# A change to a kernel

A Trainium2 kernel in raw Bass. Each change is traced through the code before it is run; then its result is given, and at the end why.

## The inputs

From the reference program:

~~~python
D_MODEL = 1024
BATCH = 1
SEQ = 256
DEPTH = 2
CHUNK = 64
N_A = DEPTH // 2
N_B = DEPTH - N_A
EPS = 1e-6
POOL_WINDOWS = (2, 4, 8, 16)
N_POOL = len(POOL_WINDOWS)
POOL_GD = D_MODEL // N_POOL
N_HEADS = 8
QK_NOPE = 128
QK_ROPE = 64
V_DIM = 128
Q_RANK = 384
KV_RANK = 256
ROPE_THETA = 10000.0
ATTN_SCALE = 1.0 / math.sqrt(QK_NOPE + QK_ROPE)
Q_BLOCK = 128
N_GROUPS = 4
EXPERTS_PER_GROUP = 8
N_EXPERTS = N_GROUPS * EXPERTS_PER_GROUP
TOP_K = 2
D_EXPERT = 512
ROW_BLOCK = 256
RMS_EPS = 1e-6
D_FF = 2816
DA_HEADS = 4
DA_HEAD_DIM = 64
DA_V_DIM = 2 * DA_HEAD_DIM
DA_WIDTH = DA_HEADS * DA_V_DIM
ML_HEADS = 4
ML_QK_DIM = 64
ML_V_DIM = 128
ML_WIDTH = ML_HEADS * ML_V_DIM
ML_CONV = 4
ML_QK_COLS = 2 * ML_HEADS * ML_QK_DIM
MIX_WIDTH = DA_WIDTH + ML_WIDTH
COLS = (DA_HEADS * 2 * DA_HEAD_DIM, DA_HEADS * 2 * DA_HEAD_DIM, DA_WIDTH,
        ML_QK_COLS, ML_WIDTH, ML_WIDTH, 2 * ML_HEADS)
SPLIT_IDX = tuple(int(s) for s in np.cumsum(COLS)[:-1])
def setup_inputs(seed=0):
    out = dict(first_inputs(seed))
    for name, value in second_inputs(seed + 1).items():
        if name != "x":
            out[name + "_2"] = value
    return out
def setup_inputs(seed=0):
    import zlib
    import numpy as np
    out = dict(_drawn_inputs(seed))
    spreads = {}
    factors = {'kv_norm': 5.195, 'q_norm': 8.0, 'router_group_b': 5.728, 'ml_conv_b_2': 7.256}
    for name, (base, spread) in spreads.items():
        noise = np.random.default_rng([zlib.crc32(name.encode()), seed]).standard_normal(out[name].shape)
        drawn = base * np.exp(spread * noise) if base else spread * noise
        out[name] = __import__('jax').numpy.asarray(drawn.astype(out[name].dtype))
    for name, factor in factors.items():
        out[name] = (out[name] * factor).astype(out[name].dtype)
    return out
~~~

## The kernel

This version passes the check below. Parts that the changes do not touch are left out, as marked.

~~~python
import math
from contextlib import ExitStack
import numpy as np
import concourse.bass as bass
from concourse import mybir
F32 = mybir.dt.float32
F32R = mybir.dt.float32r
U32 = mybir.dt.uint32
ALU = mybir.AluOpType
ACT = mybir.ActivationFunctionType
AX = mybir.AxisListType
EPS = 1e-6
# ... lines 13 to 53 left out
class Own:
    def __init__(self, sem):
        self.sem, self.n = sem, 0
    def up(self):
        self.n += 1
        return self.sem
# ... lines 60 to 114 left out
def build(nc, W):
    with ExitStack() as ctx:
        top = [(nc.sbuf_base + 63) // 64 * 64]
        place = {}
        def sb(name, shape, dt=F32, at=None):
            size = int(np.prod(shape[1:])) * 4
# ... lines 121 to 124 left out
            return nc.alloc_sbuf_tensor_at(name, shape, dt, offset=off)
        def sem(name):
            return ctx.enter_context(nc.semaphore(name))
# ... lines 128 to 132 left out
        VE = sb("VE", [128, NVEC])
        RB = sb("RB", [128, 3, 1024])
        RR = sb("RR", [128, 72])
        JK = sb("JK", [128, 1024])
        SM = sb("SM", [128, 512])
        MH = sb("MH", [128, 16])
        WK = sb("WK", [128, 13440])
        IX = sb("IX", [128, 32], U32)
        FLAG = sb("FLAG", [128, 2], U32)
        SPLIT = sb("SPLIT", [128, HOME, 2, 2048], F32R, at=place["RING"])
        HTH = sb("HTH", [128, 2, 8, 128], F32R, at=place["HT"])
        HTL = sb("HTL", [128, 2, 8, 128], F32R, at=place["XS"])
        WR = sb("WR", [128, 13440], F32R, at=place["WK"])
        HFH = sb("HFH", [128, 22, 256], F32R, at=place["WK"])
        HFL = sb("HFL", [128, 22, 256], F32R, at=place["WK"] + 22 * 1024)
        GWH = sb("GWH", [128, 64], F32R)
        GWL = sb("GWL", [128, 64], F32R)
        PS = ctx.enter_context(nc.psum_tensor("PS", [128, 8, 512], F32))
        s_x_in = [sem("s_x_in0"), sem("s_x_in1")]
        s_ve, s_cs = sem("s_ve"), sem("s_cs")
        s_first, s_row, s_lam_in = sem("s_first"), [sem("s_row0"), sem("s_row1")], [sem("s_lam_in0"), sem("s_lam_in1")]
        s_slot = [sem(f"s_slot{i}") for i in range(NS)]
        s_out = sem("s_out")
        s_v, s_p = sem("s_v"), sem("s_p")
        s_sq, s_rs, s_xsa, s_xsd, s_x = (sem(n) for n in ("s_sq", "s_rs", "s_xsa", "s_xsd", "s_x"))
        s_mh = sem("s_mh")
        s_psq, s_prs, s_pt = sem("s_psq"), sem("s_prs"), sem("s_pt")
        s_tp, s_hth, s_htl = sem("s_tp"), sem("s_hth"), sem("s_htl")
        s_hi, s_lo, s_unit = sem("s_hi"), sem("s_lo"), sem("s_unit")
        s_pg, s_pht, s_po = sem("s_pg"), sem("s_pht"), sem("s_po")
        (s_hd, s_hc, s_lg, s_lt, s_lb, s_nm, s_sg, s_dd, s_ee, s_pick, s_cnt, s_most, s_S, s_G, s_flag) = (
            sem(n) for n in ("s_hd", "s_hc", "s_lg", "s_lt", "s_lb", "s_nm", "s_sg", "s_dd", "s_ee", "s_pick", "s_cnt",
                             "s_most", "s_S", "s_G", "s_flag"))
        (s_ga, s_xe, s_gate, s_up, s_silu, s_hg, s_grt, s_gt, s_ht, s_he, s_dn, s_ya, s_yd, s_cb, s_cx) = (
            sem(n) for n in ("s_ga", "s_xe", "s_gate", "s_up", "s_silu", "s_hg", "s_grt", "s_gt", "s_ht", "s_he", "s_dn",
                             "s_ya", "s_yd", "s_cb", "s_cx"))
        o_ld = [[sem(f"o_ld{l}{k}") for k in range(2)] for l in range(2)]
        o_up, o_silu, o_hf, o_dn, o_x = ([sem(f"{n}{l}") for l in range(2)] for n in ("o_up", "o_silu", "o_hf", "o_dn", "o_x"))
        (s_kh, s_kl, s_lsq, s_lrs, s_latv, s_lata, s_latp, s_mo) = (
            sem(n) for n in ("s_kh", "s_kl", "s_lsq", "s_lrs", "s_latv", "s_lata", "s_latp", "s_mo"))
        (s_tq, s_sw, s_qr, s_sc, s_pm, s_mx, s_ex, s_pw, s_pt3, s_ptc, s_pv, s_oh, s_ol) = (
            sem(n) for n in ("s_tq", "s_sw", "s_qr", "s_sc", "s_pm", "s_mx", "s_ex", "s_pw", "s_pt3", "s_ptc", "s_pv", "s_oh",
                             "s_ol"))
        s_ev, s_gs, s_hv, s_hfh, s_hfl, s_half = (sem(n) for n in ("s_ev", "s_gs", "s_hv", "s_hfh", "s_hfl", "s_half"))
        (s_r0, s_gr, s_vr, s_vt, s_gv, s_gx, s_gp, s_gwh, s_gwl, s_mq, s_mc, s_dv, s_mrc, s_mp1, s_mw, s_yd0, s_ysq, s_yrs, s_ydn,
         s_yt, s_qkc, s_mv1, s_cov, s_cos, s_mvc, s_so, s_unc, s_mdm, s_mmin, s_mxe, s_mqk, s_mem, s_mce,
         s_ms, s_ym, s_nsq, s_nrs, s_ymn) = (
            sem(n) for n in ("s_r0", "s_gr", "s_vr", "s_vt", "s_gv", "s_gx", "s_gp", "s_gwh", "s_gwl", "s_mq", "s_mc", "s_dv", "s_mrc", "s_mp1", "s_mw", "s_yd0",
                             "s_ysq", "s_yrs", "s_ydn", "s_yt", "s_qkc", "s_mv1", "s_cov", "s_cos", "s_mvc", "s_so", "s_unc",
                             "s_mdm", "s_mmin", "s_mxe", "s_mqk", "s_mem", "s_mce", "s_ms", "s_ym", "s_nsq", "s_nrs", "s_ymn"))
        slabs = slabs_of(W)
        RINGS = ring_of()
        def cs(name, p=128):
            o, w = CST[name]
            return CS[0:p, o:o + w]
        def ve(name):
            o, w = VEC[name]
            return VE[:, o:o + w]
        def row_of(name):
            o, w = ROWS[name]
            return W["rows"][0:1, o:o + w].to_broadcast([128, w])
        def slot_view(s):
            return RING[:, s, :] if s < HOME else WK[:, 13440 - SLOT:13440]
        def slab(name):
            return slot_view(RINGS[name][0])
        def landed(name):
            return s_slot[RINGS[name][0]], RINGS[name][1]
        def freed(name):
            if name == "pm":
                return s_pg, 8
            if name == "pool_w":
                return s_po, 8
# ... lines 205 to 208 left out
            if name[0] == "down":
                return s_dn, 33 * name[1] + name[2] + name[3] + 1
# ... lines 211 to 213 left out
        mo = Area()
        w = [0]
        def al(n, of=None):
# ... lines 217 to 219 left out
        mo.S = al(2048).rearrange("p (b n) -> p b n", b=2)
        mo.G = al(2048).rearrange("p (b n) -> p b n", b=2)
        mo.XE = al(2048).rearrange("p (k c n) -> p k c n", k=2, c=8)
        mo.GT = al(512).rearrange("p (k n) -> p k n", k=2)
        mo.HG = al(512).rearrange("p (k n) -> p k n", k=4)
        mo.HE = al(256).rearrange("p (k n) -> p k n", k=2)
        mo.Y = al(1024)
        mo.L = al(72).rearrange("p (b n) -> p b n", b=2)
        mo.G8, mo.M8, mo.V8, mo.E8 = (al(16).rearrange("p (b n) -> p b n", b=2) for _ in range(4))
        mo.T4 = al(64).rearrange("p (b g e) -> p b g e", b=2, g=4)
        mo.OH = al(8).rearrange("p (b n) -> p b n", b=2)
        mo.IG = al(2)
        mo.IE = al(4).rearrange("p (b n) -> p b n", b=2)
        mo.NM, mo.SG, mo.GP, mo.DD, mo.EE, mo.W1, mo.W2 = (al(2) for _ in range(7))
        mo.A1, mo.A2, mo.A, mo.GM, mo.PO = (al(64).rearrange("p (b n) -> p b n", b=2) for _ in range(5))
        assert w[0] <= 13440 - SLOT, w[0]
        mo.LT = SM[0:36, 256:512]
        mo.GO = SM[:, 128:192].rearrange("p (b n) -> p b n", b=2)
        mo.BUF = [WK[:, 6144 * k:6144 * k + 6144] for k in range(2)]
        mo.HFO = WK[:, 12288:12800].rearrange("p (f n) -> p f n", f=2)
        mo.GS = JK[:, 0:512].rearrange("p (f n) -> p f n", f=2)
# ... lines 241 to 302 left out
        def load_slab(sp, name):
# ... lines 304 to 306 left out
            width = slabs[name].shape[1]
            dst = RING[:, s, 2048:2048 + width] if name[0] == "unit" else slot_view(s)[:, 0:width]
            sp.dma_start(dst, slabs[name]).then_inc(s_slot[s], 16)
        def overflow_loads(sp, l):
            sp.wait_ge(s_cb, 32 * l + 32)
            sp.wait_ge(s_ya, 8 * l + 8)
# ... lines 313 to 324 left out
            sp.wait_ge(o_dn[l], 64)
            sp.wait_ge(o_silu[l], 128)
            sp.wait_ge(o_x[l], 64)
        def sync_program(sp):
            xsrc = W["x"].rearrange("(b p) n -> p b n", p=128)
            for b in range(2):
                sp.dma_start(X[:, b, :], xsrc[:, b, :]).then_inc(s_x_in[b], 16)
            sp.dma_start(VE[:, :], W["vec"]).then_inc(s_ve, 16)
            sp.dma_start(CS[:, :], W["cst"]).then_inc(s_cs, 16)
            for stage in STAGES:
                for i, name in enumerate(slabs_in(stage)):
                    s = RINGS[name][0]
                    if s == HOME and i < NS and stage == "moe1":
                        sp.wait_ge(s_unit, UNIT["ffn00"])
                    load_slab(sp, name)
                if stage == "pool":
                    for n, dst in (("pool_b", RB[:, 0, :]), ("pool_scale", RB[:, 1, :]), ("r0", RR[:, 0:36]),
                                   ("r1", RR[:, 36:72]), ("final", RB[:, 2, :])):
                        sp.dma_start(dst, row_of(n)).then_inc(s_first, 16)
                if stage[:3] == "moe":
                    l = int(stage[3])
                    sp.wait_ge(s_flag, l + 1)
                    over = sp.value_load(FLAG[0:1, l:l + 1], min_val=0, max_val=1)
                    with sp.If(over > 0):
                        overflow_loads(sp, l)
            for b in range(2):
                sp.wait_ge(s_x, 2 * 10 + b + 1)
                sp.dma_start(W["out"][128 * b:128 * b + 128, :], X[:, b, :]).then_inc(s_out, 16)
            sp.wait_ge(s_unit, UNITS)
            sp.wait_ge(s_psq, 12)
            sp.wait_ge(s_out, 32)
        def pool_program(po):
            own = Own(s_p)
            def inverse_rms(out, ss, n, after, times, done):
                q = times ** -2.0
                po.wait_ge(*after)
                po.tensor_scalar(out, ss, q / n, q * EPS, ALU.mult, ALU.add).then_inc(own.up(), 1)
                po.wait_ge(own.sem, own.n)
                po.tensor_tensor(out, out, MH[:, 0:out.shape[1]], ALU.pow).then_inc(done, 1)
            po.memset(MH[:, :], -0.5).then_inc(s_mh, 1)
            po.wait_ge(s_mh, 1)
            def norm(n, b):
                inverse_rms(SM[:, 2 + b:3 + b], SM[:, b:b + 1], 1024, (s_sq, 2 * n + b + 1), 1.0, s_rs)
            for n, stage in enumerate(STAGES[0:5]):
                for b in range(2):
                    norm(n, b)
                if stage == "mla":
                    for z, size in ((0, 256), (2, 384)):
                        inverse_rms(SM[:, 12 + z:14 + z], SM[:, 8 + z:10 + z], size, (s_lsq, z + 2), 1.0, s_lrs)
            for b in range(2):
                norm(5, b)
            for j, stage in enumerate(SECOND):
                if stage[:3] == "mix":
                    l = int(stage[3])
                    for h in range(4):
                        inverse_rms(mx.RSM[:, 2 * h:2 * h + 2], mx.SSM[:, 2 * h:2 * h + 2], 128,
                                    (s_nsq, 8 * l + 2 * h + 2), 1.0, s_nrs)
                    inverse_rms(mx.RSD, mx.SSD, 128, (s_ysq, 8 * l + 8), 1.0 - lam_init(l), s_yrs)
                for b in range(2):
                    inverse_rms(SM[:, 6 + b:7 + b], SM[:, 4 + b:5 + b], 1024, (s_psq, 2 * j + b + 1),
                                post_place(stage)[2], s_prs)
                    if j + 1 < len(SECOND):
                        norm(6 + j, b)
        def three(pe, out, left, right, start, stop):
            (lh, ll), (rh, rl) = left, right
            pe.matmul(out, ll, rh, start=start, stop=False)
            pe.matmul(out, lh, rl, start=False, stop=False)
            return pe.matmul(out, lh, rh, start=False, stop=stop)
        def pe_pool(pe):
            M = slab("pm")[:, 0:2048].rearrange("p (b g t) -> p b g t", b=2, g=4)
            PW = slab("pool_w")[:, 0:2048].rearrange("p (a d) -> p a d", a=8)
            def out(g):
                pe.wait_ge(s_pht, g + 1)
                for b in range(2):
                    o = PS[:, 4 + 2 * b + g // 2, (g % 2) * 256:(g % 2) * 256 + 256]
# ... lines 400 to 438 left out
        def pe_moe(pe, l):
# ... lines 440 to 478 left out
                pe.transpose(PS[:, 3, 128:256], mo.G[:, 1, g * 128:g * 128 + 128], ident).then_inc(s_grt, 1)
            def gate_up(e):
                g, i = divmod(e, 4)
                pb = e % 2
                if e >= 2:
                    pe.wait_ge(s_hg, 32 * l + e - 1)
                for z, name in enumerate(("gate", "up")):
                    pe.wait_ge(*landed((name, l, e)))
                    v = slab((name, l, e)).rearrange("p (c n) -> p c n", c=8)
                    for c in range(8):
                        if z == 0 and i == 0 and c % 4 == 0:
                            pe.wait_ge(s_xe, 16 * l + 2 * g + c // 4 + 1)
                        for q in range(4):
                            t = pe.matmul(PS[32 * q:32 * q + 32, pb, z * 128:z * 128 + 128],
                                          mo.XE[:, g % 2, c, 32 * i:32 * i + 32], v[:, c, 128 * q:128 * q + 128],
                                          start=c == 0, stop=c == 7)
                    t.then_inc(s_up if z else s_gate, 1)
            def down(e):
                g, i = divmod(e, 4)
                pb = e % 2
                pe.wait_ge(s_hg, 32 * l + e + 1)
                if i == 0:
                    pe.wait_ge(s_gt, 8 * l + g + 1)
                if e % 4 == 3 and e < 31:
                    pe.wait_ge(s_xe, 16 * l + 2 * g + 4)
                    pe.wait_ge(s_gt, 8 * l + g + 2)
                if e:
                    pe.wait_ge(s_he, 32 * l + e)
                pe.transpose(PS[:, 3, 0:128], mo.HG[:, 2 + pb, :], ident).then_inc(s_ht, 1)
                pe.wait_ge(s_he, 32 * l + e + 1)
                if i == 0 and g:
                    pe.wait_ge(s_ya, 8 * l + g)
                    pe.wait_ge(s_yd, 8 * l + g)
                m = 4 if e < 31 else 2
                for z in range(4 // m):
                    pe.wait_ge(*landed(("down", l, e, z)))
                    v = slab(("down", l, e, z))[:, 0:1024 * m].rearrange("p (c n) -> p c n", c=m)
                    for h in range(2):
                        for c in range(m):
                            f = m * z + c
                            t = pe.matmul(PS[32 * i:32 * i + 32, 4 + h, :], mo.HE[:, pb, 32 * f:32 * f + 32],
                                          v[:, c, 512 * h:512 * h + 512], start=f == 0, stop=f == 3)
                    t.then_inc(s_dn, 1)
            def combine(g):
                if g == 0:
                    pe.wait_ge(s_flag, l + 1)
                pe.wait_ge(s_ya, 8 * l + g + 1)
                pe.wait_ge(s_yd, 8 * l + g + 1)
                pe.wait_ge(s_gt, 8 * l + g + 1)
                for b in range(2):
                    for h in range(2):
                        if b:
                            pe.wait_ge(*added(l, g, 0, h))
                        elif g:
                            pe.wait_ge(*added(l, g - 1, 1, h))
                        pe.matmul(PS[:, 6 + h, :], mo.GT[:, g % 2, b * 128:b * 128 + 128],
                                  mo.Y[:, h * 512:h * 512 + 512], start=True, stop=True).then_inc(s_cb, 1)
            for e in range(33):
                if e < 32:
                    if e % 4 == 0:
                        gather(e // 4)
                    gate_up(e)
                    if e % 4 == 0:
                        gate_rows(e // 4)
                if e:
                    down(e - 1)
                    if (e - 1) % 4 == 0 and e > 1:
                        combine((e - 1) // 4 - 1)
            combine(7)
            over = pe.value_load(FLAG[0:1, l:l + 1], min_val=0, max_val=1)
            with pe.If(over > 0):
                pe_overflow(pe, l)
        def added(l, g, b, h):
            if g == 7 and h == 1:
                return s_x, 2 * (1 + 2 * l) + b + 1
            return s_cx, 30 * l + (4 * g + 2 * b + h + 1 if g < 7 else 29 + b)
        def pe_overflow(pe, l):
            pe.wait_ge(s_gt, 8 * l + 8)
            pe.wait_ge(s_ya, 8 * l + 8)
            pe.wait_ge(s_x, 2 * (1 + 2 * l) + 2)
            for i in range(64):
                e, hf = divmod(i, 2)
                k = i % 2
                wg, wu, wd = (mo.BUF[k][:, 2048 * z:2048 * z + 2048] for z in range(3))
                pe.wait_ge(o_ld[l][k], 48 * (i // 2 + 1))
                views = [z.rearrange("p (c n) -> p c n", c=8) for z in (wg, wu)]
                dv = wd.rearrange("p (c n) -> p c n", c=2)
                for f in range(2):
                    if i:
                        pe.wait_ge(o_hf[l], 2 * i + f - 1)
                    for z in range(2):
                        for c in range(8):
                            t = pe.matmul(PS[:, f, z * 256:z * 256 + 256], views[z][:, c, f * 128:f * 128 + 128],
                                          HT[:, c, :], start=c == 0, stop=c == 7)
                    t.then_inc(o_up[l], 1)
                pe.wait_ge(o_hf[l], 2 * i + 2)
                if e and hf == 0:
                    pe.wait_ge(o_x[l], 2 * e)
                for f in range(2):
                    for b in range(2):
                        for h in range(2):
                            t = pe.matmul(PS[:, 4 + 2 * b + h, :], mo.HFO[:, f, b * 128:b * 128 + 128],
                                          dv[:, f, h * 512:h * 512 + 512], start=f == 0 and hf == 0,
                                          stop=f == 1 and hf == 1)
                t.then_inc(o_dn[l], 1)
            pe.wait_ge(o_silu[l], 128)
            pe.wait_ge(o_x[l], 64)
        def pe_mla(pe):
# ... lines 587 to 688 left out
            def scores(h):
# ... lines 690 to 694 left out
                elif h == 0:
# ... lines 696 to 723 left out
            def out(s, blocks=(0, 1), half=None, done=None):
# ... lines 725 to 736 left out
                t.then_inc(s_unit if done is None else done, 1)
# ... lines 738 to 763 left out
            out(3, (0,), done=s_mo)
# ... lines 765 to 773 left out
        def pe_rows(pe, stage, b):
            j, u0 = SECOND.index(stage), UNIT[stage]
            for i in range(4):
# ... lines 777 to 788 left out
                elif i % 2:
# ... lines 790 to 792 left out
        def pe_ffn(pe, stage, after):
# ... lines 794 to 803 left out
            for fp in range(2, 11):
                for z in range(2):
# ... lines 806 to 808 left out
                    for fq in range(2):
# ... lines 810 to 820 left out
                        elif z:
                            t.then_inc(s_ev, 1)
            def down(k, blocks, done, before=None):
# ... lines 824 to 835 left out
                if done:
                    t.then_inc(done, 1)
# ... lines 838 to 843 left out
        def pe_mix(pe, stage, after):
# ... lines 845 to 966 left out
            def out(k, b, done=None, before=None):
# ... lines 968 to 977 left out
                if done:
                    t.then_inc(done, 1)
# ... lines 980 to 1051 left out
        def scalar_program(ac):
            junk = [None]
            def square(src, total, done, view=None):
                if junk[0]:
                    ac.wait_ge(*junk[0])
                n = int(np.prod(src.shape[1:]))
                dst = JK[:, 0:n] if view is None else view
                ac.activation(dst, src, ACT.Square, accum_out=total).then_inc(done[0], 1)
                junk[0] = done
            def hi(u):
                ac.wait_ge(*landed(("unit", u)))
                ac.activation(unit_part(u, 0), loaded(u), ACT.Copy).then_inc(s_hi, 1)
# ... lines 1064 to 1068 left out
            def norm(n, b):
# ... lines 1070 to 1072 left out
                ac.activation(XS[:, b, 0:512], X[:, b, 0:512], ACT.Copy, scale=SM[:, 2 + b:3 + b]).then_inc(s_xsa, 1)
            def halves(stage, b):
                base, gain = turn_base(stage) + 4 * b, ve(f"ng{stage[3]}{dict(ffn0=0, mix=2, ffn1=4)[stage[0:3] + stage[4:]]}")
                for c in range(8):
                    if c % 2 == 0:
                        ac.wait_ge(s_tp, base + c // 2 + 1)
                    ac.activation(HTH[:, b, c, :], PS[:, 4 + c // 2, (c % 2) * 128:(c % 2) * 128 + 128], ACT.Copy,
# ... lines 1080 to 1100 left out
            def next_rows(stage):
# ... lines 1102 to 1105 left out
                else:
# ... lines 1107 to 1109 left out
                    elif stage == "mix0":
# ... lines 1111 to 1120 left out
            def moe(l):
                n = 1 + 2 * l
                base = turn_base(f"moe{l}")
                gain = ve(f"ffn{l}")
                for b in range(2):
                    norm(n, b)
                if l == 0:
                    ac.wait_ge(s_ve, 16)
                    ac.wait_ge(s_cs, 16)
                for j in (1, 3):
                    ac.wait_ge(s_tp, base + j + 1)
                    for c in (2 * j, 2 * j + 1):
                        ac.activation(HT[:, c, :], PS[:, j, (c % 2) * 256:(c % 2) * 256 + 256], ACT.Copy,
                                      scale=gain[:, c:c + 1]).then_inc(s_hc, 1)
                ac.wait_ge(s_nm, l + 1)
                for b in range(2):
                    ac.activation(SM[:, 16 + 4 * b:20 + 4 * b], mo.L[:, b, 0:4], ACT.Exp, bias=mo.NM[:, b:b + 1],
                                  accum_out=mo.SG[:, b:b + 1]).then_inc(s_sg, 1)
                ac.wait_ge(s_dd, l + 1)
                ac.activation(mo.EE, mo.DD, ACT.Exp).then_inc(s_ee, 1)
                ac.wait_ge(s_mh, 1)
                ac.activation(SM[0:1, 200 + l:201 + l], MH[0:1, 0:1], ACT.Silu)
                for e in range(33):
                    if e < 32:
                        g, pb = e // 4, e % 2
                        ac.wait_ge(s_up, 32 * l + e + 1)
                        if e >= 2:
                            ac.wait_ge(s_hg, 32 * l + e - 1)
                        ac.activation(mo.HG[:, pb, :], PS[:, pb, 0:128], ACT.Silu).then_inc(s_silu, 1)
                        if e % 4 == 0:
                            ac.wait_ge(s_grt, 8 * l + g + 1)
                            if g >= 2:
                                ac.wait_ge(s_cb, 32 * l + 4 * (g - 2) + 4)
                            ac.activation(mo.GT[:, g % 2, :], PS[:, 3, 0:256], ACT.Copy).then_inc(s_gt, 1)
                        if e == 8 and l == 1:
                            next_rows("ffn00")
                    if e and (e - 1) % 4 == 3:
                        g = (e - 1) // 4
                        ac.wait_ge(s_dn, 33 * l + e + (1 if e == 32 else 0))
                        if g:
                            ac.wait_ge(s_cb, 32 * l + 4 * g)
                        ac.activation(mo.Y[:, 0:512], PS[:, 4, :], ACT.Copy).then_inc(s_ya, 1)
                ac.wait_ge(s_flag, l + 1)
                over = ac.value_load(FLAG[0:1, l:l + 1], min_val=0, max_val=1)
                with ac.If(over > 0):
                    ac.wait_ge(s_cb, 32 * l + 32)
                    ac.wait_ge(s_x, 2 * n + 2)
                    for i in range(64):
                        for f in range(2):
                            ac.wait_ge(o_up[l], 2 * i + f + 1)
                            if i:
                                ac.wait_ge(o_hf[l], 2 * i + f - 1)
                            ac.activation(mo.GS[:, f, :], PS[:, f, 0:256], ACT.Silu).then_inc(o_silu[l], 1)
                    ac.wait_ge(o_dn[l], 64)
                    ac.wait_ge(o_x[l], 64)
            def mla():
                n, base = 2, turn_base("mla")
                for u in range(3):
                    hi(u)
                for b in range(2):
                    norm(n, b)
                for j in range(4):
                    ac.wait_ge(s_tp, base + j + 1)
                    chunk = [(c, PS[:, j, (c % 2) * 256:(c % 2) * 256 + 256]) for c in (2 * j, 2 * j + 1)]
                    for gain, dst in ((ve("kv_in"), ml.HKH), (ve("attn"), HTH)):
                        for c, o in chunk:
                            if dst is HTH:
                                ac.activation(HTH[:, :, c, :], pair(o), ACT.Copy, scale=gain[:, c:c + 1]).then_inc(s_kh, 1)
                            else:
                                ac.activation(dst[:, c, :], o, ACT.Copy, scale=gain[:, c:c + 1]).then_inc(s_kh, 1)
                hi(3)
                hi(4)
                ac.wait_ge(s_unit, 1)
                for b in range(2):
                    square(PS[:, 4, b * 256:b * 256 + 256], SM[:, 8 + b:9 + b], (s_lsq, b + 1))
                ac.wait_ge(s_unit, 2)
                ac.activation(ml.TQ[:, 0, :], PS[:, 5, 0:256], ACT.Copy).then_inc(s_lata, 1)
                hi(5)
                ac.wait_ge(s_latp, 2)
                for c in range(2):
                    ac.activation(ml.CKH[:, c, :], PS[:, 0, 256 * c:256 * c + 256], ACT.Copy,
# ... lines 1202 to 1207 left out
                for c in range(3):
                    ac.activation(ml.CQH[:, c, :], PS[:, 1 + c // 2, (c % 2) * 256:(c % 2) * 256 + 256], ACT.Copy,
                                  scale=ve("q_norm")[:, c:c + 1]).then_inc(s_lata, 1)
                hi(7)
                for b in range(2):
                    for hf in range(2):
                        i = 2 * b + hf
                        ac.wait_ge(*((s_latp, 7 + i) if i < 3 else (s_unit, 6)))
                        ac.activation(ml.V[:, b, hf * 512:hf * 512 + 512], PS[:, 4 + i, :], ACT.Copy).then_inc(s_lata, 1)
                def q_nope(q):
                    for z in range(2):
                        h = 4 * q + 2 * z
                        ac.wait_ge(*((s_unit, 7 + 2 * q) if z else (s_latp, 10 + 2 * q)))
                        ac.activation(ml.QN[:, h:h + 2, :], PS[:, 4 + z, :].rearrange("p (h n) -> p h n", h=2),
                                      ACT.Copy).then_inc(s_lata, 1)
                def q_rope(r):
# ... lines 1224 to 1227 left out
                    elif r == 0:
                        ac.wait_ge(s_latv, 3)
                    ac.activation(ml.TQ[:, k, :], PS[:, 6 + k, 0:256], ACT.Copy).then_inc(s_tq, 1)
# ... lines 1231 to 1237 left out
                def turn(h):
# ... lines 1239 to 1241 left out
                    ac.activation(ml.PT[:, h % 2, :], PS[:, 2, 0:384], ACT.Copy).then_inc(s_ptc, 1)
                def values(h):
                    ac.wait_ge(s_pv, h + 1)
                    ac.activation(HTH[:, :, h, :], pair(PS[:, 3, 0:256]), ACT.Copy).then_inc(s_oh, 1)
# ... lines 1246 to 1267 left out
            def ffn(stage):
# ... lines 1269 to 1277 left out
                for b in range(2):
                    ac.wait_ge(s_vt, 2 * i + b + 1)
                    ac.activation(HFH[:, 0:4, b * 128:b * 128 + 128], PS[:, 2 * b, :].rearrange("p (f n) -> p f n", f=4),
                                  ACT.Copy).then_inc(s_hfh, 1)
                def gated(f):
# ... lines 1283 to 1288 left out
                    ac.activation(HFH[:, f, :], ff.VV[:, f % 2, :], ACT.Copy).then_inc(s_hfh, 1)
# ... lines 1290 to 1300 left out
            def mix(stage):
                l, j = int(stage[3]), SECOND.index(stage)
                u0 = UNIT[stage]
                def head(i):
# ... lines 1305 to 1307 left out
                    ac.activation(mx.TQ[:, i % 2, :], PS[:, HEAD_BANK[i % 4], 0:256], ACT.Copy).then_inc(s_tq, 1)
                def column(h):
                    ac.wait_ge(*((s_unit, u0 + 5 + h // 2) if h % 2 else (s_mc, 2 * l + h // 2 + 1)))
                    ac.activation(mx.QK[:, h, 3:259], PS[:, HEAD_BANK[h], 0:256], ACT.Copy).then_inc(s_qkc, 1)
# ... lines 1312 to 1319 left out
                def probs(h):
# ... lines 1321 to 1323 left out
                    for i, (a, z) in enumerate(((0, 128), (128, 384))):
                        ac.activation(mx.P[:, h % 2, 1, a:z], mx.P[:, h % 2, 1, a:z], ACT.Copy,
                                      scale=s[:, 2 + i:3 + i]).then_inc(s_mp1, 1)
                def weights(h):
# ... lines 1328 to 1330 left out
                    ac.activation(mx.AT[:, h % 2, :], PS[:, 7, 0:384], ACT.Copy).then_inc(s_ptc, 1)
                def outs(h):
                    ac.wait_ge(s_pv, 8 + 4 * l + h + 1)
                    ac.activation(mx.YD[:, :, h * 128:h * 128 + 128], pair(PS[:, 4, 0:256]), ACT.Copy).then_inc(s_yd0, 1)
# ... lines 1335 to 1338 left out
                def turned(c, bank):
                    if c % 2 == 0:
                        ac.wait_ge(s_yt, 4 * l + {4: 1, 6: 2, 0: 3, 2: 4}[c])
                    ac.activation(HTH[:, :, c, :], pair(PS[:, bank, (c % 2) * 256:(c % 2) * 256 + 256]), ACT.Copy,
# ... lines 1343 to 1351 left out
                ac.activation(GWH[:, :], ve(f"gw{l}"), ACT.Copy).then_inc(s_gwh, 1)
                for b in range(2):
                    ac.wait_ge(*((s_unit, u0 + 2) if b else (s_r0, 2 * j + 1)))
                    ac.activation(mx.DV[:, b, :], PS[:, 2 * b, :], ACT.Copy).then_inc(s_dv, 1)
                    hi(u0 + 5 + 2 * b)
                    ac.wait_ge(*((s_unit, u0 + 4) if b else (s_r0, 2 * j + 2)))
                    ac.activation(mx.MV[:, b, :, 0:128], PS[:, 2 * b + 1, :].rearrange("p (h n) -> p h n", h=4),
                                  ACT.Copy).then_inc(s_mvc, 1)
# ... lines 1360 to 1444 left out
        def vector_program(dv):
            own = Own(s_v)
            def settle():
                dv.wait_ge(own.sem, own.n)
# ... lines 1449 to 1463 left out
            def post(stage, b):
# ... lines 1465 to 1471 left out
                dv.tensor_tensor(X[:, b, :], X[:, b, :], XS[:, b, :], ALU.add).then_inc(s_x, 1)
# ... lines 1473 to 1487 left out
            def pool():
# ... lines 1489 to 1494 left out
                for g in range(4):
# ... lines 1496 to 1499 left out
                    if g == 2:
# ... lines 1501 to 1504 left out
                        dv.tensor_tensor(X[:, 0, :], X[:, 0, :], RB[:, 0, :], ALU.add).then_inc(own.up(), 1)
                dv.wait_ge(s_xsa, 2)
                dv.tensor_tensor(X[:, 1, :], X[:, 1, :], RB[:, 0, :], ALU.add).then_inc(own.up(), 1)
                dv.wait_ge(s_po, 8)
                for b in range(2):
# ... lines 1510 to 1513 left out
                    dv.tensor_tensor(X[:, b, :], X[:, b, :], j, ALU.add).then_inc(s_x, 1)
            def route(l):
# ... lines 1516 to 1521 left out
                dv.tensor_tensor(mo.L, PS[:, 4, 0:72].rearrange("p (b n) -> p b n", b=2),
                                 RR[:, 36 * l:36 * l + 36].unsqueeze(1).to_broadcast([128, 2, 36]),
                                 ALU.add).then_inc(own.up(), 1)
# ... lines 1525 to 1543 left out
                for b in range(2):
                    dv.tensor_reduce(mo.E8[:, b, :], mo.T4[:, b, :, :].rearrange("p g e -> p e g"), AX.X,
                                     ALU.add).then_inc(own.up(), 1)
# ... lines 1547 to 1554 left out
                dv.scalar_tensor_tensor(mo.IE, mo.IG.unsqueeze(2).to_broadcast([128, 2, 2]), 8.0, mo.IE, ALU.mult,
                                        ALU.add).then_inc(own.up(), 1)
                dv.tensor_tensor(mo.DD, mo.V8[:, :, 1], mo.V8[:, :, 0], ALU.subtract).then_inc(s_dd, 1)
                dv.wait_ge(s_ee, l + 1)
                dv.tensor_scalar(mo.W1, mo.EE, 1.0, None, ALU.add).then_inc(own.up(), 1)
# ... lines 1560 to 1570 left out
                dv.tensor_tensor(mo.A, mo.A1, mo.A2, ALU.add).then_inc(s_pick, 1)
# ... lines 1572 to 1575 left out
                dv.tensor_tensor(mo.GM, mo.A1, mo.A2, ALU.add).then_inc(own.up(), 1)
                dv.tensor_scalar(mo.PO, mo.A, -BIG, BIG, ALU.mult, ALU.add).then_inc(own.up(), 1)
                settle()
                dv.wait_ge(s_cnt, l + 1)
                dv.tensor_tensor(mo.PO, mo.PO, PS[:, 5, 0:64].rearrange("p (b n) -> p b n", b=2),
                                 ALU.add).then_inc(own.up(), 1)
# ... lines 1582 to 1598 left out
                                     cs("iota")[:, 0:C].unsqueeze(1).to_broadcast([128, n, C]),
                                     mo.PO[:, b, e0:e0 + n].unsqueeze(2).to_broadcast([128, n, C]),
                                     ALU.is_equal).then_inc(s_S, 1)
            def gates(l, phase):
                e0, n = ((0, 4), (4, 28))[phase]
                dv.wait_ge(s_S, 4 * l + 2 * phase + 2)
                for b in range(2):
                    dv.tensor_tensor(mo.G[:, b, e0 * C:(e0 + n) * C].rearrange("p (e s) -> p e s", e=n),
                                     mo.S[:, b, e0 * C:(e0 + n) * C].rearrange("p (e s) -> p e s", e=n),
                                     mo.GM[:, b, e0:e0 + n].unsqueeze(2).to_broadcast([128, n, C]),
                                     ALU.mult).then_inc(s_G, 1)
            def moe(l):
                n, base = 1 + 2 * l, turn_base(f"moe{l}")
                gain = ve(f"ffn{l}")
                for b in range(2):
                    norm_tail(n, b)
                for j in (0, 2):
                    dv.wait_ge(s_tp, base + j + 1)
                    dv.tensor_tensor(HT[:, 2 * j:2 * j + 2, :], PS[:, j, :].rearrange("p (c n) -> p c n", c=2),
                                     gain[:, 2 * j:2 * j + 2].unsqueeze(2).to_broadcast([128, 2, 256]),
                                     ALU.mult).then_inc(s_hd, 1)
                route(l)
                def gathered(g):
                    for r in range(2):
                        dv.wait_ge(s_ga, 16 * l + 2 * g + r + 1)
                        if g >= 2:
                            dv.wait_ge(s_up, 32 * l + 4 * (g - 2) + 4)
                        dv.tensor_tensor(mo.XE[:, g % 2, 4 * r:4 * r + 4, :],
                                         PS[:, 2 + r, :].rearrange("p (c n) -> p c n", c=4),
                                         gain[:, 4 * r:4 * r + 4].unsqueeze(2).to_broadcast([128, 4, 128]),
                                         ALU.mult).then_inc(s_xe, 1)
                def add(g):
                    for b in range(2):
                        for h in range(2):
                            x = X[:, b, h * 512:h * 512 + 512]
                            dv.wait_ge(s_cb, 32 * l + 4 * g + 2 * b + h + 1)
                            dv.tensor_tensor(x, x, PS[:, 6 + h, :], ALU.add).then_inc(added(l, g, b, h)[0], 1)
                for e in range(33):
                    if e < 32:
                        pb = e % 2
                        if e % 4 == 0:
                            gathered(e // 4)
                        if e == 1:
                            gates(l, 1)
                        dv.wait_ge(s_silu, 32 * l + e + 1)
                        dv.tensor_tensor(mo.HG[:, 2 + pb, :], mo.HG[:, pb, :], PS[:, pb, 128:256],
                                         ALU.mult).then_inc(s_hg, 1)
                    if e:
                        d = e - 1
                        dv.wait_ge(s_ht, 32 * l + d + 1)
                        if d >= 2:
                            dv.wait_ge(s_dn, 33 * l + d - 1)
                        dv.tensor_copy(mo.HE[:, d % 2, :], PS[:, 3, 0:128]).then_inc(s_he, 1)
                        g = d // 4
                        if d % 4 == 3:
                            dv.wait_ge(s_dn, 33 * l + d + (2 if d == 31 else 1))
                            if g:
                                dv.wait_ge(s_cb, 32 * l + 4 * g)
                            dv.tensor_copy(mo.Y[:, 512:1024], PS[:, 5, :]).then_inc(s_yd, 1)
                        if d % 4 == 0 and e > 1:
                            add(g - 1)
                add(7)
                dv.wait_ge(s_flag, l + 1)
                over = dv.value_load(FLAG[0:1, l:l + 1], min_val=0, max_val=1)
                with dv.If(over > 0):
                    overflow(l)
            def overflow(l):
                dv.wait_ge(s_ya, 8 * l + 8)
                dv.wait_ge(s_x, 2 * (1 + 2 * l) + 2)
                for i in range(64):
                    e, hf = divmod(i, 2)
                    for f in range(2):
                        dv.wait_ge(o_silu[l], 2 * i + f + 1)
                        if i:
                            dv.wait_ge(o_dn[l], i)
                        dv.tensor_tensor(mo.HFO[:, f, :], mo.GS[:, f, :], PS[:, f, 256:512],
                                         ALU.mult).then_inc(o_hf[l], 1)
                    if hf:
                        for b in range(2):
                            x = X[:, b, :].rearrange("p (a n) -> p a n", a=2)
                            dv.wait_ge(o_dn[l], i + 1)
                            if e:
                                dv.wait_ge(o_x[l], 2 * e)
                            dv.scalar_tensor_tensor(x, PS[:, 4 + 2 * b:6 + 2 * b, :], mo.GO[:, b, e:e + 1], x, ALU.mult,
                                                    ALU.add).then_inc(o_x[l], 1)
                dv.wait_ge(o_x[l], 64)
            def mla():
                base, cos, sin = turn_base("mla"), cs("cos"), cs("sin")
                for u in range(3):
                    lo(u)
                for b in range(2):
                    norm_tail(2, b)
                for j in range(4):
                    for z, (gain, high, low) in enumerate(((ve("kv_in"), ml.HKH, ml.HKL), (ve("attn"), HTH, HTL))):
                        for c in (2 * j, 2 * j + 1):
# ... lines 1694 to 1716 left out
                dv.tensor_tensor(ml.KR, ml.KR, ml.R2, ALU.add).then_inc(s_latv, 1)
# ... lines 1718 to 1737 left out
                def rotate(r):
# ... lines 1739 to 1746 left out
                    dv.tensor_tensor(ml.QR[:, r, :], ml.QR[:, r, :], ml.R2, ALU.add).then_inc(s_qr, 1)
                def scores(h):
# ... lines 1749 to 1752 left out
                    dv.scalar_tensor_tensor(p, PS[:, h % 2, 0:384], ATT, cs("mask"), ALU.mult, ALU.add).then_inc(s_pm, 1)
# ... lines 1754 to 1786 left out
                for b in range(2):
                    x = X[:, b, :].rearrange("p (a n) -> p a n", a=2)
                    dv.wait_ge(*((s_unit, 14) if b else (s_mo, 1)))
                    dv.tensor_tensor(x, x, PS[:, 4 + 2 * b:6 + 2 * b, :], ALU.add).then_inc(s_x, 1)
# ... lines 1791 to 1830 left out
            def mix(stage):
# ... lines 1832 to 1837 left out
                def rotate(q):
# ... lines 1839 to 1845 left out
                    dv.tensor_tensor(dst, dst, mx.R2, ALU.add).then_inc(s_qr, 1)
                def scores(h):
                    for d in range(2):
# ... lines 1849 to 1852 left out
                        dv.scalar_tensor_tensor(p, PS[:, 5 + d, 0:384], 0.125, cs("mask"), ALU.mult,
                                                ALU.add).then_inc(s_pm, 1)
# ... lines 1855 to 1869 left out
                def conv(h):
# ... lines 1871 to 1873 left out
                    dv.tensor_scalar(co, mx.QK[:, h, 0:256], cw[:, h:h + 1], cb[:, h:h + 1], ALU.mult,
                                     ALU.add).then_inc(s_cov, 1)
                    for j in range(1, 4):
                        dv.wait_ge(s_cov, at + j)
                        dv.scalar_tensor_tensor(co, mx.QK[:, h, j:j + 256], cw[:, 4 * j + h:4 * j + h + 1], co, ALU.mult,
                                                ALU.add).then_inc(s_cov, 1)
# ... lines 1880 to 1885 left out
                def decays(h):
# ... lines 1887 to 1890 left out
                    dv.tensor_scalar(e[:, 0:256], PS[:, 0, 0:256], mx.UT[:, 0, h:h + 1], 0.0, ALU.add,
                                     ALU.min).then_inc(s_mmin, 1)
                    dv.tensor_scalar(e[:, 256:384], PS[:, 0, 256:384], mx.UT[:, 1, h:h + 1], 0.0, ALU.add,
# ... lines 1894 to 1927 left out
                dv.tensor_reduce(mx.LT[:, 0:2], lv[:, :, 0, :], AX.X, ALU.add).then_inc(s_gv, 1)
# ... lines 1929 to 1932 left out
                dv.tensor_scalar(mx.GI[r4, :], PS[0:4, 4, 0:256], gb[r4, 0:1], None, ALU.add).then_inc(s_gv, 1)
                dv.tensor_scalar(mx.GF[r4, :], PS[0:4, 4, 256:512], gb[r4, 1:2], None, ALU.add).then_inc(s_gv, 1)
# ... lines 1935 to 1942 left out
                dv.tensor_tensor_scan(mx.FC[r4, :], mx.GF[r4, :], mx.GF[r4, :], 0.0, ALU.add,
                                      ALU.bypass).then_inc(own.up(), 1)
                dv.tensor_scalar(mx.LT[:, 4:5], mx.LT[:, 4:5], lam_init(l), None, ALU.add).then_inc(own.up(), 1)
# ... lines 1946 to 1951 left out
                dv.tensor_tensor(mx.NEM[r4, :], mx.FC[r4, :], mx.MM[r4, :], ALU.add).then_inc(s_gv, 1)
# ... lines 1953 to 2036 left out
        def _(po):
            pool_program(po)
def constants():
    cst = np.zeros((128, NCST), np.float32)
    def put(name, a):
        o, w = CST[name]
        cst[:a.shape[0], o:o + w] = a
# ... lines 2044 to 2071 left out
def layouts(a):
    vec = np.zeros((128, NVEC), np.float32)
    def put(name, v):
        o, w = VEC[name]
        vec[:v.shape[0], o:o + w] = v
# ... lines 2077 to 2104 left out
def in_slabs(a):
    def slab(w):
        n = w.ndim
        w = w.reshape(*w.shape[:-2], w.shape[-2] // 128, 128, w.shape[-1])
        w = w.transpose(*range(n - 2), n - 1, n - 2, n)
        return np.ascontiguousarray(w.reshape(*w.shape[:-2], -1))
    return {"pool_w": slab(a["pool_w"][0].reshape(1024, 256)), "w_gate": slab(a["w_gate"]), "w_up": slab(a["w_up"]),
            "w_down": slab(a["w_down"]), "units": in_units(a, slab)}
def in_units(a, slab):
# ... lines 2114 to 2137 left out
    for u, w in enumerate(parts):
        w = w.reshape(128, -1)
        units[u, :, 0:w.shape[1]] = w
# ... lines 2141 to 2147 left out
def declare(nc, f):
    W = {k: nc.dram_tensor("in_" + k, v.shape, mybir.dt.from_np(v.dtype), kind="ExternalInput").ap()
# ... lines 2150 to 2161 left out
~~~

## The check

Each version is built for the chip and then run in the instruction-level simulator with its race detector on. The run must end, and the outputs must be finite and agree with the reference within bounds. A version can fail by a data race, a semaphore race, a deadlock, NaN or inf, wrong values, a read of memory that it has not written, or a refusal by the build. The simulator fills memory that was never written with NaN and refuses most reads of bytes that still belong to an earlier tile. The race detector takes semaphore waits and drains, with what follows from them, as order. Queue order serves between TensorE's matmuls and transposes, except in the row-tile case below; on another engine it does not order a compute instruction's write after an earlier compute instruction's read, whatever the distance. It also counts as data races, when nothing orders them, two engines on one PSUM bank and 32-partition quadrant, reads included; two matmuls from different row tiles of one tiling mode into one bank and quadrant; and two Pool instructions in which different Q7 cores both read or both write the same 16 partitions, the cores being counted from each operand's start partition. A wait on an engine's compute instruction covers its earlier compute instructions. Most reads of SBUF or PSUM bytes last written under another tensor's name are refused, padding included.

## Change 1, to the kernel above

~~~diff
--- before.py
+++ after.py
@@ -358,9 +358,7 @@
             def inverse_rms(out, ss, n, after, times, done):
                 q = times ** -2.0
                 po.wait_ge(*after)
-                po.tensor_scalar(out, ss, q / n, q * EPS, ALU.mult, ALU.add).then_inc(own.up(), 1)
-                po.wait_ge(own.sem, own.n)
-                po.tensor_tensor(out, out, MH[:, 0:out.shape[1]], ALU.pow).then_inc(done, 1)
+                po.tensor_scalar(out, ss, EPS, -0.5, ALU.add, ALU.pow).then_inc(done, 1)
             po.memset(MH[:, :], -0.5).then_inc(s_mh, 1)
             po.wait_ge(s_mh, 1)
             def norm(n, b):
~~~

### Trace

1. The single hunk is inside `inverse_rms` of `pool_program`.
 - Removed: the `tensor_scalar` computing `ss * (q / n) + q * EPS` with `own.up()` on `s_p`, the wait on `s_p`, and the `tensor_tensor` pow that reads `MH`.
 - Added: one Pool `tensor_scalar(out, ss, EPS, -0.5, ALU.add, ALU.pow)` that increments `done`.
 - Touched: SM columns 2-3, 6-7 and 12-15, `mx.RSM`, `mx.RSD`, and `s_rs`, `s_lrs`, `s_nrs`, `s_yrs`, `s_prs`, `s_p`. No PSUM is involved.

2. Does anything else need `s_p`? `own = Own(s_p)` is local to `pool_program`, and its only printed wait was the removed `po.wait_ge(own.sem, own.n)`. The semaphore now stays at 0 and no printed wait names it. `done` still rises once per call: norm n=0 gives `s_rs` 1 and 2, and n=1 gives 3 and 4. Consumers see the same counts, so nothing hangs here.

3. Is the new write less ordered than the old one? The old first instruction also wrote `out` straight after `po.wait_ge(*after)`. For norm(0,0) that is `s_sq >= 1`, and for norm(5,1) it is `s_sq >= 12`. The new instruction writes the same bytes after the same wait, so a write after a consumer's read is ordered exactly as before. The removed wait ordered the in-place read and write of `out` by the pow instruction after the `tensor_scalar`, and that intermediate no longer exists. `ss` comes from the engine that increments `after`. No hazard is added.

4. Do neighbouring Pool instructions conflict? Norms b=0 and b=1 write SM columns 2 and 3 and read columns 0 and 1, over partitions 0-127 from the same start. Each Q7 core keeps its own 16 partitions, and no call reads an earlier call's `out`. The Trainium skill's GPSIMD page warns of one core reading what another wrote in the preceding Pool instruction; that does not occur here. `MH` is still written under `s_mh` and still read by the ScalarE Silu behind `ac.wait_ge(s_mh, 1)`.

5. Is the instruction legal? Both operands are in SBUF, both scalars are fp32 immediates, and the shapes are [128,1], [128,2] or, for `mx.RSD`, [128,8], with `mx.RSD` matching `mx.SSD` as before. The old code used two-op `tensor_scalar` and `ALU.pow` on this engine separately. The Trainium skill does not say whether pow may be the second op of a Pool `tensor_scalar`; no printed rule refuses it. A small doubt remains.

6. Does the arithmetic still match? The old form gave (ss·q/n + q·EPS)^-0.5, which is times/sqrt(ss/n + EPS). The new form gives 1/sqrt(ss + EPS), with `n` and `q` unused. The two agree only if `ss` already holds times^-2 times the mean. The printed producer is `ac.activation(dst, src, ACT.Square, accum_out=total)`, with no scale. By the Trainium skill's page on activation tables, the accumulator adds the fp32 results along the free dimension, so `ss` is a sum.

7. Numbers follow for rows of unit mean square. At first trip norm(0,0), n=1024, ss is 1024: old result 1, new result 1/32. In the middle, MLA's size=256 gives 1/16 and size=384 gives about 1/19.6. In the mix stages, size=128 gives about 1/11.3, and `mx.RSD` also loses `1.0 - lam_init(l)`. The post norms lose 1/32 and `post_place(stage)[2]`.

8. Could a consumer restore the factor? ScalarE applies `scale=SM[:, 2 + b:3 + b]` directly to X, and the gains come from `ve(...)` in the unchanged inputs. MLA's size-256 and size-384 calls set latent scales that get plain `kv_norm` and `q_norm` gains. The logits are `PS[:, 4, 0:72]` plus `RR` bias, so logits 32 times smaller alter softmax and top-2 choice. Expert outputs enter X by plain add. The post-norm application and some `ss` producers are in left-out lines, but the printed `square` calls for `SM[:, 8 + b:9 + b]` carry no mean scaling.

9. Do NaN or inf arise first? The base is a sum of squares plus 1e-6, so it is positive, and the results shrink. Exponents of smaller logits stay bounded. A changed expert load raises FLAG at most, and that branch is coded. The error stays finite.

10. Ordering, counts and memory survive the change. The missing division by n is certain on every schedule and makes normalised activations about 11 to 32 times too small. The forecast is finite outputs that are far from the reference.

Verdict before the run: it gives wrong values (chance of passing: 3 in 100).

### Result

The version was refused by the build.

~~~text
AssertionError: tensor_scalar on nc.gpsimd: op0=add and op1=pow must each be one of bypass, add, subtract, mult, max, min, is_equal, is_gt, is_ge, is_le, is_lt, the Pool engine's TENSOR_SCALAR op set (neuron-cc: NCC_IXCG966 "Instruction engine check failed (Pool)"; a bit-vector op pair is a Vector-engine-only form there, NCC_IBIR766). not_equal and the bit-vector ops run on nc.vector.tensor_scalar; divide, pow, mod and abs_max on neither engine's tensor_scalar
  line 2036, in _: pool_program(po)
  line 368, in pool_program: norm(n, b)
  line 365, in norm: inverse_rms(SM[:, 2 + b:3 + b], SM[:, b:b + 1], 1024, (s_sq, 2 * n + b + 1), 1.0, s_rs)
  line 361, in inverse_rms: po.tensor_scalar(out, ss, EPS, -0.5, ALU.add, ALU.pow).then_inc(done, 1)
~~~

## Why change 1 failed

Another version passed the same check. Against the failing version (the hunks that bear on the fault; 7 others are left out):

~~~diff
--- before.py
+++ after.py
@@ -358,7 +359,9 @@
             def inverse_rms(out, ss, n, after, times, done):
                 q = times ** -2.0
                 po.wait_ge(*after)
-                po.tensor_scalar(out, ss, EPS, -0.5, ALU.add, ALU.pow).then_inc(done, 1)
+                po.tensor_scalar(out, ss, q / n, q * EPS, ALU.mult, ALU.add).then_inc(own.up(), 1)
+                po.wait_ge(own.sem, own.n)
+                po.tensor_tensor(out, out, MH[:, 0:out.shape[1]], ALU.pow).then_inc(done, 1)
             po.memset(MH[:, :], -0.5).then_inc(s_mh, 1)
             po.wait_ge(s_mh, 1)
             def norm(n, b):
~~~

The fault is the operator pair in the one added line, `po.tensor_scalar(out, ss, EPS, -0.5, ALU.add, ALU.pow)`. The message states the deciding rule: on `nc.gpsimd`, `op0` and `op1` of `tensor_scalar` must each come from a list of bypass, add, subtract, mult, max, min and five comparisons. `add` is in it and `pow` is not; the message adds that pow is on neither engine's `tensor_scalar`.

The builder emits the Pool program through `pool_program(po)`. The memset of `MH` is accepted, then the first call, `norm(n, b)` with n=0 and b=0, reaches `inverse_rms` and the assertion stops the build. The refusal comes before any value is computed.

The repair's printed hunk restores `ALU.mult, ALU.add` in `tensor_scalar`, both in the list, then the wait on `own.sem`, then `po.tensor_tensor(out, out, MH[:, 0:out.shape[1]], ALU.pow)`. Pow there is an elementwise `tensor_tensor` against the -0.5 tile, a form that the passing kernel builds. This cures the cause, and it also brings back `q / n` and `q * EPS`.

On a chip. The build refuses this version, so no program exists and nothing reaches a chip.

The trace in hindsight. Step 5 went wrong. It noticed that the old code used "two-op `tensor_scalar` and `ALU.pow` on this engine separately", then closed with "no printed rule refuses it" and left only "A small doubt". It thus let the absence of a printed rule stand for legality. The code before the change pointed the other way: it kept an `MH` tile of -0.5, an extra instruction and a semaphore wait to take pow through `tensor_tensor` (the tile's only other printed reader is the ScalarE Silu), a costly detour if the scalar form were allowed. No Pool `tensor_scalar` with pow is printed in the kernel before the change.

Steps 6 and 7 found a second fault: `n` and `q` are no longer used, so 1/sqrt(ss + EPS) replaces times/sqrt(ss/n + EPS). The arithmetic is correct for plain sums of squares, and the passing version does not have the fault, but its effect on outputs is not run. Step 10 ranked it first although a build refusal precedes any value. Steps 2 to 4 hold on the printed lines.

To carry over. When a change fuses a Pool `tensor_scalar` and a separate pow `tensor_tensor` into one `tensor_scalar`, check each ALU operator against the set the Pool form allows before tracing values; a constant tile kept to feed pow is a hint that the scalar form is refused.
